# A change to a kernel

A Trainium2 kernel in Tile for eight cores. Each change is traced through the code before it is run; then its result is given, and at the end why.

## The inputs

From the reference program:

~~~python
D_MODEL = 1024
BATCH = 1
SEQ = 2048
DEPTH = 1
N_MIXERS = 2
EPS = 1e-6
ATT_Q_HEADS = 16
ATT_KV_HEADS = 4
ATT_GROUP = ATT_Q_HEADS // ATT_KV_HEADS
ATT_HEAD_DIM = 64
WINDOW = 128
ATT_BLOCK = 128
REL_BUCKETS = 32
REL_MAX_DIST = 128
RET_HEADS = 4
RET_QK_DIM = D_MODEL // RET_HEADS
RET_V_DIM = 2 * RET_QK_DIM
RET_CHUNK = 128
ROPE_BASE = 10000.0
FFN_HIDDEN = -(-8 * D_MODEL // (3 * 256)) * 256
kernel_name = 'hybrid_swa_sink_retention_encoder'
_drawn_inputs = setup_float32
def setup_float32(seed: int = 0) -> dict:
    key = jax.random.key(0)
    ks = jax.random.split(key, 20)
    D = D_MODEL
    n_att = (DEPTH + N_MIXERS - 1) // N_MIXERS
    n_ret = DEPTH // N_MIXERS
    f32 = jnp.float32
    def w(k, shape, fan_in, scale=1.0):
        return jax.random.normal(k, shape, f32) * (scale * fan_in ** -0.5)
    att_qkv_w = (ATT_Q_HEADS + 2 * ATT_KV_HEADS) * ATT_HEAD_DIM
    ret_in_w = 2 * RET_HEADS * RET_QK_DIM + 2 * RET_HEADS * RET_V_DIM
    gam = 1.0 - np.exp(np.linspace(math.log(1 / 32), math.log(1 / 512), RET_HEADS))
    base_logit = jnp.asarray(np.log(gam / (1.0 - gam)), f32)
    return {
        'x': jax.random.normal(ks[0], (BATCH, SEQ, D), f32),
        'c': jax.random.normal(ks[1], (BATCH, D), f32),
        'rel_bias': jax.random.normal(ks[2], (REL_BUCKETS, ATT_Q_HEADS), f32) * 0.5,
        'att_w_qkv': w(ks[3], (n_att, D, att_qkv_w), D),
        'att_w_o': w(ks[4], (n_att, ATT_Q_HEADS * ATT_HEAD_DIM, D), ATT_Q_HEADS * ATT_HEAD_DIM),
        'att_sink': jax.random.normal(ks[5], (n_att, ATT_Q_HEADS), f32),
        'ret_w_in': w(ks[6], (n_ret, D, ret_in_w), D),
        'ret_w_o': w(ks[7], (n_ret, RET_HEADS * RET_V_DIM, D), RET_HEADS * RET_V_DIM),
        'ret_decay_fwd': base_logit[None] + 0.1 * jax.random.normal(ks[8], (n_ret, RET_HEADS), f32),
        'ret_decay_bwd': base_logit[None] + 0.1 * jax.random.normal(ks[9], (n_ret, RET_HEADS), f32),
        'ada_w': w(ks[10], (DEPTH, D, 6 * D), D, 0.5),
        'ada_b': 0.02 * jax.random.normal(ks[11], (DEPTH, 6 * D), f32),
        'mix_norm_pre': 1.0 + 0.05 * jax.random.normal(ks[12], (DEPTH, D), f32),
        'mix_norm_post': 1.0 + 0.05 * jax.random.normal(ks[13], (DEPTH, D), f32),
        'ffn_norm_pre': 1.0 + 0.05 * jax.random.normal(ks[14], (DEPTH, D), f32),
        'ffn_norm_post': 1.0 + 0.05 * jax.random.normal(ks[15], (DEPTH, D), f32),
        'ffn_w_in': w(ks[16], (DEPTH, D, 2 * FFN_HIDDEN), D),
        'ffn_w_out': w(ks[17], (DEPTH, FFN_HIDDEN, D), FFN_HIDDEN),
    }
def setup_float32(seed=0):
    import zlib
    import numpy as np
    out = dict(_drawn_inputs(seed))
    spreads = {}
    factors = {'att_sink': 8.0,
     'mix_norm_pre': 4.959,
     'mix_norm_post': 3.444,
     'ffn_norm_pre': 3.089,
     'ffn_norm_post': 4.093}
    for name, (base, spread) in spreads.items():
        noise = np.random.default_rng([zlib.crc32(name.encode()), seed]).standard_normal(out[name].shape)
        drawn = base * np.exp(spread * noise) if base else spread * noise
        out[name] = __import__('jax').numpy.asarray(drawn.astype(out[name].dtype))
    for name, factor in factors.items():
        out[name] = (out[name] * factor).astype(out[name].dtype)
    return out
def setup_inputs():
    return {k: jnp.asarray(v).astype(jnp.bfloat16) for k, v in setup_float32(0).items()}
~~~

## The kernel

This version passes the check below. Lines that stand in the diff are not repeated here, as marked.

~~~python
import math
# ... lines 2 to 7 stand in the diff
ALU = mybir.AluOpType
ACTF = mybir.ActivationFunctionType
GROUPS = [list(range(8))]
# ... lines 11 to 16 stand in the diff
        rel = r - 255
        n = abs(rel)
        nb, max_exact = 16, 8
        nf = np.float32(max(n, 1))
        large = max_exact + int(
            np.float32(np.log(nf / np.float32(max_exact))) / np.float32(math.log(128 / max_exact)) * np.float32(nb - max_exact)
        )
        large = min(large, nb - 1)
        t[(nb if rel > 0 else 0) + (n if n < max_exact else large), r] = 1.0
        if n > 128:
            t[32, r] = NEG
    return t
def kernel(tc, ins, outs):
    nc = tc.nc
    x = ins["x"][0]
    out = outs[0][0]
    wqkv = ins["att_w_qkv"][0]
    wo = ins["att_w_o"][0]
    adaw = ins["ada_w"][0]
    win = ins["ffn_w_in"][0]
    wout = ins["ffn_w_out"][0]
    onehot_d = nc.inline_tensor(_bucket_table(), name="bucket_onehot")
    edge = np.zeros((8, 2), np.float32)
    edge[0, 0] = 8 * NEG
    edge[7, 1] = 8 * NEG
    edge_d = nc.inline_tensor(edge, name="edge_mask")
    ident_d = nc.inline_tensor(np.eye(128, dtype=np.float32), name="ident128")
    pid = nc.partition_id()
    from contextlib import ExitStack
    with ExitStack() as es:
        const = es.enter_context(tc.sbuf_pool(name="const", bufs=1))
        wpool = es.enter_context(tc.sbuf_pool(name="wts", bufs=12))
        act = es.enter_context(tc.sbuf_pool(name="act", bufs=1))
        work = es.enter_context(tc.sbuf_pool(name="work", bufs=2))
        dram = es.enter_context(tc.tile_pool(name="dram", bufs=1, space=bass.MemoryType.DRAM))
# ... lines 52 to 144 stand in the diff
        nc.vector.tensor_copy(ident16[:], ident_f[:])
        flip = const.tile([128, 128], BF16, name="flip")
        nc.vector.tensor_copy(flip[:], ident_f[:, ::-1])
        th = const.tile([128, 8], F32, name="th")
        nc.scalar.activation(th[:], c_sb[:], ACTF.Tanh, scale=0.5)
        cu = const.tile([128, 8], F32, name="cu")
# ... lines 151 to 156 stand in the diff
        m1s = const.tile([1, 256], F32, name="m1s")
        nc.vector.tensor_copy(m1s[:], m1p[0:1, 0:256])
        m1 = const.tile([8, 256], F32, name="m1")
        with tc.collective(replica_groups=GROUPS, shared_outs=[m1[:]], sems=1) as cc:
# ... lines 161 to 176 stand in the diff
        nc.vector.tensor_copy(ncol[:], nps[:])
        nc.vector.tensor_tensor(m1[:], m1[:], ab1[:], ALU.add)
        t1 = psT.tile([128, 2, 8], F32, name="t1", tag="t")
        for h in range(2):
            nc.tensor.transpose(t1[:, h, :], m1[:, h * 128 : (h + 1) * 128], ident_f[0:8, 0:8])
        sh1 = const.tile([128, 8], F32, name="sh1")
        a1 = const.tile([128, 8], F32, name="a1")
        nc.vector.tensor_copy(sh1[:].rearrange("p (r h) -> p r h", h=2), t1[:, :, 0:4].rearrange("p h r -> p r h"))
        nc.vector.scalar_tensor_tensor(
            a1[:].rearrange("p (r h) -> p r h", h=2),
            t1[:, :, 4:8].rearrange("p h r -> p r h"),
            1.0,
            ncol[:, 0:8].rearrange("p (r h) -> p r h", h=2),
# ... lines 190 to 237 stand in the diff
        t2 = psT.tile([128, 4, 8], F32, name="t2", tag="t")
        for q in range(4):
            nc.tensor.transpose(t2[:, q, :], m2[:, q * 128 : (q + 1) * 128], ident_f[0:8, 0:8])
        sh2 = const.tile([128, 8], F32, name="sh2")
        a2 = const.tile([128, 8], F32, name="a2")
        nc.vector.tensor_copy(sh2[:].rearrange("p (r q) -> p r q", q=4), t2[:, :, 2:4].rearrange("p q r -> p r q"))
        nc.vector.scalar_tensor_tensor(
            a2[:].rearrange("p (r q) -> p r q", q=4),
            t2[:, :, 4:6].rearrange("p q r -> p r q"),
            1.0,
            ncol[:, 8:16].rearrange("p (r q) -> p r q", q=4),
            ALU.add,
            ALU.mult,
        )
        G = []
        for i, (r0, nm) in enumerate(((0, "mix_norm_post"), (6, "ffn_norm_post"))):
            g = act.tile([128, 1024], F32, name=f"G{i}")
            nc.gpsimd.dma_start(
                out=g[:], in_=md[r0 : r0 + 2, :].rearrange("r n -> (r n)").partition_broadcast(128)
            )
            npb = b2k("npb")
            nc.gpsimd.dma_start(out=npb[:], in_=ins[nm][0].partition_broadcast(128))
# ... lines 260 to 299 stand in the diff
        def attention(b):
# ... lines 301 to 360 stand in the diff
                junk = b2k("junk")
                nc.scalar.activation(junk[:, 0:512], ps2[i][:], ACTF.Square, accum_out=sq[:, i : i + 1])
            s = work.tile([128, 1], F32, name="sq1", bufs=4)
            nc.vector.tensor_tensor(s[:], sq[:, 0:1], sq[:, 1:2], ALU.add)
            return rstd_of(s[:], name)
        x2 = [act.tile([128, 1024], F32, name=f"x2_{b}") for b in range(2)]
        h2T, gT = [None, None], [None, None]
        def attn_out(b):
            ps2 = [psG.tile([128, 512], F32, name="pso", tag="g") for _ in range(2)]
            for k in range(8):
                for i in range(2):
                    wv = wot[k // 4][:].rearrange("p (k n) -> p k n", k=4)
                    nc.tensor.matmul(
                        ps2[i][:], aT[b][:, k, :], wv[:, k % 4, i * 512 : (i + 1) * 512],
# ... lines 375 to 380 stand in the diff
                nc.vector.tensor_tensor(x2[b][:, sl], x2[b][:, sl], xs[:, b, sl], ALU.add)
            ssq = work.tile([128, 1], F32, name="ssq", bufs=8)
# ... lines 383 to 390 stand in the diff
            h2T[b] = act.tile([128, 8, 128], BF16, name=f"h2T{b}", tag=f"ah{b}")
            for k in range(8):
                dst = h2T[b][:, k, :]
                if k % 2 == 0:
                    nc.vector.tensor_scalar(dst, tp[:, k, :], a2[:, k : k + 1], sh2[:, k : k + 1], ALU.mult, ALU.add)
                else:
                    nc.scalar.activation(
                        dst, tp[:, k, :], ACTF.Identity, bias=sh2[:, k : k + 1], scale=a2[:, k : k + 1]
                    )
        def ffn_in(b):
            gT[b] = act.tile([128, 22, 128], BF16, name=f"gT{b}", tag=f"hg{b}")
            for f in range(11):
                v = wit[f][:].rearrange("p (k s n) -> p k s n", k=8, s=2)
                ps = psG.tile([128, 4, 128], F32, name="psf", tag="g")
                for m in range(4):
                    for k in range(8):
                        nc.tensor.matmul(
                            ps[:, m, :],
                            v[:, k, m // 2, (m % 2) * 128 : (m % 2) * 128 + 128],
                            h2T[b][:, k, :],
                            start=k == 0,
                            stop=k == 7,
                        )
                t = work.tile([128, 2, 128], F32, name="tanh", bufs=2)
                nc.scalar.activation(t[:], ps[:, 0:2, :], ACTF.Tanh, scale=0.5)
                u = work.tile([128, 2, 128], F32, name="u", bufs=2)
                nc.vector.scalar_tensor_tensor(u[:], t[:], 1.0, ps[:, 0:2, :], ALU.add, ALU.mult)
# ... lines 418 to 423 stand in the diff
            for k in range(22):
                for i in range(2):
                    n = 4 if k < 20 else 2
                    wv = wut[k // 4][:, : n * 1024].rearrange("p (k n) -> p k n", k=n)
                    nc.tensor.matmul(
                        ps2[i][:], gT[b][:, k, :], wv[:, k % 4, i * 512 : (i + 1) * 512],
                        start=k == 0, stop=k == 21,
                    )
            r = ssq_psum(ps2, "ry")
            mine[b] = b2k(f"mine{b}")
            for i in range(2):
                sl = slice(i * 512, (i + 1) * 512)
                tmp = work.tile([128, 512], F32, name="tmp", tag="f2k", bufs=3)
# ... lines 437 to 457 stand in the diff
        gather(1)
~~~

## The check

Each version is built for the chip and then run in the instruction-level simulator with its race detector on. The run must end, and the outputs must be finite and agree with the reference within bounds. A version can fail by a data race, a semaphore race, a deadlock, NaN or inf, wrong values, a read of memory that it has not written, or a refusal by the build. The simulator fills memory that was never written with NaN and refuses most reads of bytes that still belong to an earlier tile. Tile gives a tile its slot at its first write; tiles of one tag take their slots in the order in which the code first writes them, while other ready work may be reordered; a deadlock over slots is found when the kernel is built.

## Change 1, to the kernel above

~~~diff
--- before.py
+++ after.py
@@ -2,6 +2,12 @@
 import numpy as np
 import concourse.bass as bass
 from concourse import mybir
+from concourse.libnrt import (
+    PhysicalAddress,
+    get_dma_mask_from_physical,
+    logical_to_physical_core_id,
+)
+from concourse.libnrt import TRN2_NUM_CORES_PER_NODE as NODE
 F32 = mybir.dt.float32
 BF16 = mybir.dt.bfloat16
 F16 = mybir.dt.float16
@@ -11,6 +17,12 @@
 NEG = -1e30
 def input_shard_spec():
     return {}
+def _to_root(arm):
+    me = arm.logical % 8
+    phys = [logical_to_physical_core_id(arm.logical - me + r, arm.node_id_4, trn_type="TRN2") for r in range(8)]
+    masks = [get_dma_mask_from_physical(p, phys[0]) for p in phys]
+    total = sum(bin(m).count("1") for m in masks[1:])
+    return me, total, PhysicalAddress.from_phys(phys[0]), masks[me]
 def _bucket_table():
     t = np.zeros((33, 512), np.float32)
     for r in range(512):
@@ -52,93 +64,52 @@
         psS = es.enter_context(tc.psum_pool(name="psS", bufs=2))
         psT = es.enter_context(tc.psum_pool(name="psT", bufs=2))
         psG = es.enter_context(tc.psum_pool(name="psG", bufs=4))
+        def b2k(name, dt=BF16):
+            return work.tile([128, 1024], dt, name=name, tag="b2k", bufs=8)
+        def wtile(name):
+            return wpool.tile([128, 4096], BF16, name=name, tag="w")
         c_sb = const.tile([128, 8], BF16, name="c_sb")
         nc.sync.dma_start(out=c_sb[:], in_=ins["c"][0].rearrange("(p j) -> p j", j=8))
-        aw1_t = wpool.tile([128, 4096], BF16, name="aw1", tag="w")
+        aw1_t = wtile("aw1")
         aw1 = aw1_t[:, 0:2048].rearrange("p (j n) -> p j n", j=8)
         nc.sync.dma_start(
             out=aw1, in_=adaw[:, bass.ds(pid * 256, 256)].rearrange("(p j) n -> p j n", j=8)
         )
-        def b2k(name, dt=BF16):
-            return work.tile([128, 1024], dt, name=name, tag="b2k", bufs=8)
-        xs = act.tile([128, 2, 1024], BF16, name="xs")
+        rb = const.tile([33, 16], BF16, name="rb")
+        nc.vector.memset(rb[32:33, :], 1.0)
+        nc.scalar.dma_start(out=rb[0:32, :], in_=ins["rel_bias"][:, :])
+        oh_f = work.tile([33, 512], F32, name="oh_f", tag="f2k", bufs=3)
+        nc.scalar.dma_start(out=oh_f[:], in_=onehot_d[:, :])
         ident_f = const.tile([128, 128], F32, name="ident_f")
         nc.scalar.dma_start(out=ident_f[:], in_=ident_d[:, :])
+        xs = act.tile([128, 2, 1024], BF16, name="xs")
         nc.sync.dma_start(
             out=xs[:], in_=x[bass.ds(pid * 256, 256), :].rearrange("(t p) d -> p t d", p=128)
         )
         xl, xr = b2k("xl"), b2k("xr")
-        nc.scalar.dma_start(out=xl[:], in_=x[bass.ds(((pid + 7) % 8) * 256 + 128, 128), :])
-        nc.scalar.dma_start(out=xr[:], in_=x[bass.ds(((pid + 1) % 8) * 256, 128), :])
+        nc.sync.dma_start(out=xl[:], in_=x[bass.ds(((pid + 7) % 8) * 256 + 128, 128), :])
+        nc.sync.dma_start(out=xr[:], in_=x[bass.ds(((pid + 1) % 8) * 256, 128), :])
         xslot = [xl[:], xs[:, 1, :], xs[:, 0, :], xr[:]]
-        def wtile(name):
-            return wpool.tile([128, 4096], BF16, name=name, tag="w")
-        wkv = wtile("wkv")
-        wkv_v = wkv[:].rearrange("p (k n) -> p k n", k=8)
-        nc.sync.dma_start(out=wkv_v, in_=wqkv[:, 1024:1536].rearrange("(k p) n -> p k n", p=128))
         nrow = const.tile([16, 128], BF16, name="nrow")
         nc.scalar.dma_start(out=nrow[0:8, :], in_=ins["mix_norm_pre"][0].rearrange("(k p) -> k p", p=128))
         nc.scalar.dma_start(out=nrow[8:16, :], in_=ins["ffn_norm_pre"][0].rearrange("(k p) -> k p", p=128))
         ab1 = const.tile([8, 256], BF16, name="ab1")
         nc.scalar.dma_start(out=ab1[:], in_=ins["ada_b"][0][0:2048].rearrange("(r n) -> r n", r=8))
-        ab2 = const.tile([8, 512], BF16, name="ab2")
-        nc.scalar.dma_start(out=ab2[:], in_=ins["ada_b"][0][2048:6144].rearrange("(r n) -> r n", r=8))
-        rb = const.tile([33, 16], BF16, name="rb")
-        nc.vector.memset(rb[32:33, :], 1.0)
-        nc.scalar.dma_start(out=rb[0:32, :], in_=ins["rel_bias"][:, :])
-        oh_f = work.tile([33, 512], F32, name="oh_f", tag="f2k", bufs=3)
-        nc.scalar.dma_start(out=oh_f[:], in_=onehot_d[:, :])
         edge_sb = const.tile([128, 2], F32, name="edge_sb")
-        nc.gpsimd.dma_start(out=edge_sb[:], in_=edge_d[bass.ds(pid, 1), :].rearrange("o n -> (o n)").partition_broadcast(128))
+        nc.gpsimd.dma_start(
+            out=edge_sb[:], in_=edge_d[bass.ds(pid, 1), :].rearrange("o n -> (o n)").partition_broadcast(128)
+        )
         sink_b = const.tile([128, 16], BF16, name="sink_b")
         nc.gpsimd.dma_start(out=sink_b[:], in_=ins["att_sink"][0].partition_broadcast(128))
-        wq = []
-        for i in range(2):
-            t = wtile(f"wq{i}")
-            nc.sync.dma_start(
-                out=t[:].rearrange("p (k n) -> p k n", k=4),
-                in_=wqkv[i * 512 : (i + 1) * 512, 0:1024].rearrange("(k p) n -> p k n", p=128),
-            )
-            wq.append(t)
-        wqp = []
-        for i in range(2):
-            t = wtile(f"wqp{i}")
-            dv = t[:].rearrange("p (k a g h d) -> p (k a) g h d", k=4, a=2, h=2, g=4)
-            sv = wq[i][:].rearrange("p (k a h g d) -> p (k a) h g d", k=4, a=2, h=2, g=4)
-            for h in range(2):
-                nc.vector.tensor_copy(dv[:, :, :, h, :], sv[:, :, h, :, :])
-            wqp.append(t)
-        aw2 = wtile("aw2")[:].rearrange("p (j n) -> p j n", j=8)
-        nc.sync.dma_start(
-            out=aw2, in_=adaw[:, bass.ds(pid * 512 + 2048, 512)].rearrange("(p j) n -> p j n", j=8)
-        )
-        wot = []
-        for i in range(2):
-            t = wtile(f"wo{i}")
-            nc.sync.dma_start(
-                out=t[:].rearrange("p (k n) -> p k n", k=4),
-                in_=wo[i * 512 : (i + 1) * 512, :].rearrange("(k p) n -> p k n", p=128),
-            )
-            wot.append(t)
-        wit = []
-        for f in range(11):
-            t = wtile(f"wi{f}")
-            v = t[:].rearrange("p (k s n) -> p k s n", k=8, s=2)
-            for s in range(2):
-                c0 = s * 2816 + f * 256
-                nc.sync.dma_start(
-                    out=v[:, :, s, :], in_=win[:, c0 : c0 + 256].rearrange("(k p) n -> p k n", p=128)
-                )
-            wit.append(t)
-        wut = []
-        for i in range(6):
-            n = 4 if i < 5 else 2
-            t = wtile(f"wu{i}")
-            nc.sync.dma_start(
-                out=t[:, : n * 1024].rearrange("p (k n) -> p k n", k=n),
-                in_=wout[i * 512 : i * 512 + n * 128, :].rearrange("(k p) n -> p k n", p=128),
-            )
-            wut.append(t)
+        oh = const.tile([33, 512], BF16, name="oh")
+        nc.vector.tensor_copy(oh[:], oh_f[:])
+        bvp = psG.tile([128, 4, 16], F32, name="bvp", tag="g")
+        for j in range(4):
+            nc.tensor.matmul(bvp[:, j, :], oh[:, j * 128 : (j + 1) * 128], rb[:], start=True, stop=True)
+        bvs = const.tile([128, 4, 16], BF16, name="bvs")
+        nc.vector.tensor_scalar(bvs[:], bvp[:], 8.0, None, ALU.mult)
+        bvd = dram.tile([512, 16], BF16, name="bvd")
+        nc.scalar.dma_start(out=bvd[:].rearrange("(j p) h -> p j h", p=128), in_=bvs[:])
         ident = const.tile([128, 128], BF16, name="ident")
         nc.vector.tensor_copy(ident[:], ident_f[:])
         ident16 = const.tile([128, 128], F16, name="ident16")
@@ -151,6 +122,14 @@
         nc.vector.scalar_tensor_tensor(cu[:], th[:], 1.0, c_sb[:], ALU.add, ALU.mult)
         cact = const.tile([128, 8], F16, name="cact")
         nc.vector.tensor_scalar(cact[:], cu[:], 0.5, None, ALU.mult)
+        mhalf = const.tile([128, 1], F32, name="mhalf")
+        nc.vector.memset(mhalf[:], -0.5)
+        def rstd_of(ssq, name):
+            r = work.tile([128, 1], F32, name=name, tag="rstd", bufs=8)
+            v = work.tile([128, 1], F32, name=name + "v", tag="rstd", bufs=8)
+            nc.vector.tensor_scalar(v[:], ssq, 1024 * 1e-6, None, ALU.add)
+            nc.gpsimd.tensor_tensor(r[:], v[:], mhalf[:], ALU.pow)
+            return r
         m1p = psG.tile([128, 512], F32, name="m1p", tag="g")
         for j in range(8):
             nc.tensor.matmul(m1p[0:1, 0:256], cact[:, j : j + 1], aw1[:, j, :], start=j == 0, stop=j == 7)
@@ -161,16 +140,80 @@
             (recv,) = cc.sems
             inc = cc.remote_dma_broadcast_einops(m1[:], m1s[:], remote_sem=recv, repeat="R p f -> S (R p) f")
             cc.wait_inc(recv, inc, acquire=[m1[:]])
-        m2p = psG.tile([128, 512], F32, name="m2p", tag="g")
-        for j in range(8):
-            nc.tensor.matmul(m2p[0:1, :], cact[:, j : j + 1], aw2[:, j, :], start=j == 0, stop=j == 7)
-        m2s = const.tile([1, 512], F32, name="m2s")
-        nc.vector.tensor_copy(m2s[:], m2p[0:1, :])
-        m2 = const.tile([8, 512], F32, name="m2")
-        with tc.collective(replica_groups=GROUPS, shared_outs=[m2[:]], sems=1) as cc:
-            (recv,) = cc.sems
-            inc = cc.remote_dma_broadcast_einops(m2[:], m2s[:], remote_sem=recv, repeat="R p f -> S (R p) f")
-            cc.wait_inc(recv, inc, acquire=[m2[:]])
+        sent1 = cc.last_trigger
+        def load(out_, in_, eng=None, gate=False):
+            d = (eng or nc.sync).dma_start(out=out_, in_=in_)
+            if gate:
+                tc.add_manual_dep(d.ins, sent1.ins.name, mybir.DependencyInfo(mybir.DependencyClass.Sync, mybir.DependencyReason.DATA))
+            return d
+        wkv = wtile("wkv")
+        wkv_v = wkv[:].rearrange("p (k n) -> p k n", k=8)
+        load(wkv_v, wqkv[:, 1024:1536].rearrange("(k p) n -> p k n", p=128), gate=True)
+        wq = []
+        for i in range(2):
+            t = wtile(f"wq{i}")
+            load(
+                t[:].rearrange("p (k n) -> p k n", k=4),
+                wqkv[i * 512 : (i + 1) * 512, 0:1024].rearrange("(k p) n -> p k n", p=128),
+            )
+            wq.append(t)
+        bias = act.tile([128, 5, 128, 16], BF16, name="bias")
+        for i, j0 in ((3, 0), (1, 256), (2, 128)):
+            load(bias[:, i, :, :], bass.AP(bvd[:].tensor, bvd[:].offset + j0 * 16, [[16, 128], [1, 2048]]).rearrange("p (k h) -> p k h", h=16))
+        nc.gpsimd.tensor_scalar(bias[:, 0, :, :], bias[:, 3, :, :], edge_sb[:, 0:1], None, ALU.add)
+        nc.gpsimd.tensor_scalar(bias[:, 4, :, :], bias[:, 1, :, :], edge_sb[:, 1:2], None, ALU.add)
+        wqp = []
+        for i in range(2):
+            t = wtile(f"wqp{i}")
+            dv = t[:].rearrange("p (k a g h d) -> p (k a) g h d", k=4, a=2, h=2, g=4)
+            sv = wq[i][:].rearrange("p (k a h g d) -> p (k a) h g d", k=4, a=2, h=2, g=4)
+            for h in range(2):
+                nc.vector.tensor_copy(dv[:, :, :, h, :], sv[:, :, h, :, :])
+            wqp.append(t)
+        aw2 = wtile("aw2")[:].rearrange("p (j n) -> p j n", j=8)
+        load(aw2, adaw[:, bass.ds(pid * 512 + 2048, 512)].rearrange("(p j) n -> p j n", j=8))
+        ab2 = const.tile([8, 512], BF16, name="ab2")
+        load(ab2[:], ins["ada_b"][0][2048:6144].rearrange("(r n) -> r n", r=8))
+        wot = []
+        for i in range(2):
+            t = wtile(f"wo{i}")
+            load(
+                t[:].rearrange("p (k n) -> p k n", k=4),
+                wo[i * 512 : (i + 1) * 512, :].rearrange("(k p) n -> p k n", p=128),
+            )
+            wot.append(t)
+        wit = []
+        for f in range(11):
+            t = wtile(f"wi{f}")
+            v = t[:].rearrange("p (k s n) -> p k s n", k=8, s=2)
+            for s in range(2):
+                c0 = s * 2816 + f * 256
+                load(v[:, :, s, :], win[:, c0 : c0 + 256].rearrange("(k p) n -> p k n", p=128))
+            wit.append(t)
+        wut = []
+        for i in range(6):
+            n = 4 if i < 5 else 2
+            t = wtile(f"wu{i}")
+            load(
+                t[:, : n * 1024].rearrange("p (k n) -> p k n", k=n),
+                wout[i * 512 : i * 512 + n * 128, :].rearrange("(k p) n -> p k n", p=128),
+            )
+            wut.append(t)
+        hT = act.tile([128, 8, 512], F16, name="hT", tag="hg0")
+        for t in (2, 1, 0, 3):
+            ssq = work.tile([128, 1], F32, name="ssq", bufs=8)
+            junk = b2k("junk")
+            nc.scalar.activation(junk[:], xslot[t], ACTF.Square, accum_out=ssq[:])
+            r = rstd_of(ssq[:], "rx")
+            xn = b2k("xn", F16)
+            nc.vector.tensor_scalar(xn[:], xslot[t], r[:], 32.0, ALU.mult, ALU.mult)
+            tp = psT.tile([128, 8, 128], F16, name="tp", tag="t")
+            for k in range(8):
+                nc.tensor.transpose(tp[:, k, :], xn[:, k * 128 : (k + 1) * 128], ident16[:])
+            if t % 2:
+                nc.vector.tensor_copy(hT[:, :, t * 128 : (t + 1) * 128], tp[:])
+            else:
+                nc.scalar.copy(hT[:, :, t * 128 : (t + 1) * 128], tp[:])
         nps = psT.tile([128, 16], BF16, name="nps", tag="t")
         nc.tensor.transpose(nps[:], nrow[:], ident[0:16, 0:16])
         ncol = const.tile([128, 16], F32, name="ncol")
@@ -190,48 +233,53 @@
             ALU.add,
             ALU.mult,
         )
-        mhalf = const.tile([128, 1], F32, name="mhalf")
-        nc.vector.memset(mhalf[:], -0.5)
-        def rstd_of(ssq, name):
-            r = work.tile([128, 1], F32, name=name, tag="rstd", bufs=8)
-            v = work.tile([128, 1], F32, name=name + "v", tag="rstd", bufs=8)
-            nc.vector.tensor_scalar(v[:], ssq, 1024 * 1e-6, None, ALU.add)
-            nc.gpsimd.tensor_tensor(r[:], v[:], mhalf[:], ALU.pow)
-            return r
-        hT = act.tile([128, 8, 512], F16, name="hT", tag="hg0")
-        for t in (2, 1, 0, 3):
-            ssq = work.tile([128, 1], F32, name="ssq", bufs=8)
-            junk = b2k("junk")
-            nc.scalar.activation(junk[:], xslot[t], ACTF.Square, accum_out=ssq[:])
-            r = rstd_of(ssq[:], "rx")
-            xn = b2k("xn", F16)
-            nc.vector.tensor_scalar(xn[:], xslot[t], r[:], 32.0, ALU.mult, ALU.mult)
-            tp = psT.tile([128, 8, 128], F16, name="tp", tag="t")
+        for k in range(8):
+            nc.vector.tensor_scalar(hT[:, k, :], hT[:, k, :], a1[:, k : k + 1], sh1[:, k : k + 1], ALU.mult, ALU.add)
+        kT = act.tile([128, 2, 512], F16, name="kT")
+        vv = act.tile([128, 4, 256], BF16, name="vv")
+        qT = act.tile([128, 2, 4, 256], F16, name="qT")
+        for pr in range(2):
+            ps = psG.tile([128, 512], F32, name="psk", tag="g")
             for k in range(8):
-                nc.tensor.transpose(tp[:, k, :], xn[:, k * 128 : (k + 1) * 128], ident16[:])
-            for k in range(8):
-                dst = hT[:, k, t * 128 : (t + 1) * 128]
-                if k % 2 == 0:
-                    nc.vector.tensor_scalar(dst, tp[:, k, :], a1[:, k : k + 1], sh1[:, k : k + 1], ALU.mult, ALU.add)
-                else:
-                    nc.scalar.activation(
-                        dst, tp[:, k, :], ACTF.Identity, bias=sh1[:, k : k + 1], scale=a1[:, k : k + 1]
-                    )
-        oh = const.tile([33, 512], BF16, name="oh")
-        nc.vector.tensor_copy(oh[:], oh_f[:])
-        bvp = psG.tile([128, 512], F32, name="bvp", tag="g")
-        nc.tensor.matmul(bvp[0:16, :], rb[:], oh[:], start=True, stop=True)
-        bvs = const.tile([16, 512], BF16, name="bvs")
-        nc.vector.tensor_scalar(bvs[:], bvp[0:16, :], 8.0, None, ALU.mult)
-        bvd = dram.tile([16, 512], BF16, name="bvd")
-        nc.scalar.dma_start(out=bvd[:], in_=bvs[:])
-        bias = act.tile([128, 16, 5, 128], BF16, name="bias")
-        base = bvd[:]
-        for i, j0 in enumerate((0, 256, 128, 0, 256)):
-            toep = bass.AP(base.tensor, base.offset + j0, [[1, 128], [512, 16], [1, 128]])
-            (nc.scalar if i % 2 else nc.sync).dma_start(out=bias[:, :, i, :], in_=toep)
-        for i, e in ((0, 0), (4, 1)):
-            nc.gpsimd.tensor_scalar(bias[:, :, i, :], bias[:, :, i, :], edge_sb[:, e : e + 1], None, ALU.add)
+                nc.tensor.matmul(
+                    ps[:], wkv_v[:, k, pr * 128 : (pr + 1) * 128], hT[:, k, :], start=k == 0, stop=k == 7
+                )
+            nc.scalar.copy(kT[:, pr, :], ps[:])
+        for t2_ in range(2):
+            ps = psG.tile([128, 2, 256], F32, name="psv", tag="g")
+            for u in range(2):
+                t = t2_ * 2 + u
+                for k in range(8):
+                    nc.tensor.matmul(
+                        ps[:, u, :],
+                        hT[:, k, t * 128 : (t + 1) * 128],
+                        wkv_v[:, k, 256:512],
+                        start=k == 0,
+                        stop=k == 7,
+                    )
+            nc.vector.tensor_copy(vv[:, t2_ * 2 : t2_ * 2 + 2, :], ps[:])
+        def q_proj(pr, g2):
+            ps = psG.tile([128, 2, 256], F32, name="psq", tag="g")
+            for u in range(2):
+                g = g2 * 2 + u
+                for k in range(8):
+                    w = wqp[k // 4][:].rearrange("p (k a g n) -> p k a g n", k=4, a=2, g=4)
+                    nc.tensor.matmul(
+                        ps[:, u, :], w[:, k % 4, pr, g, :], hT[:, k, 128:384], start=k == 0, stop=k == 7
+                    )
+            nc.vector.tensor_copy(qT[:, pr, g2 * 2 : g2 * 2 + 2, :], ps[:, :, ::-1])
+        q_proj(0, 0)
+        q_proj(0, 1)
+        m2p = psG.tile([128, 512], F32, name="m2p", tag="g")
+        for j in range(8):
+            nc.tensor.matmul(m2p[0:1, :], cact[:, j : j + 1], aw2[:, j, :], start=j == 0, stop=j == 7)
+        m2s = const.tile([1, 512], F32, name="m2s")
+        nc.vector.tensor_copy(m2s[:], m2p[0:1, :])
+        m2 = const.tile([8, 512], F32, name="m2")
+        with tc.collective(replica_groups=GROUPS, shared_outs=[m2[:]], sems=1) as cc:
+            (recv,) = cc.sems
+            inc = cc.remote_dma_broadcast_einops(m2[:], m2s[:], remote_sem=recv, repeat="R p f -> S (R p) f")
+            cc.wait_inc(recv, inc, acquire=[m2[:]])
         nc.vector.tensor_tensor(m2[:], m2[:], ab2[:], ALU.add)
         md = dram.tile([8, 512], F32, name="md")
         nc.scalar.dma_start(out=md[:], in_=m2[:])
@@ -260,40 +308,6 @@
             nc.gpsimd.tensor_tensor(g[:], g[:], npb[:], ALU.mult)
             nc.gpsimd.tensor_scalar(g[:], g[:], 32.0, None, ALU.mult)
             G.append(g)
-        kT = act.tile([128, 2, 512], F16, name="kT")
-        vv = act.tile([128, 4, 256], BF16, name="vv")
-        qT = act.tile([128, 2, 4, 256], F16, name="qT")
-        for pr in range(2):
-            ps = psG.tile([128, 512], F32, name="psk", tag="g")
-            for k in range(8):
-                nc.tensor.matmul(
-                    ps[:], wkv_v[:, k, pr * 128 : (pr + 1) * 128], hT[:, k, :], start=k == 0, stop=k == 7
-                )
-            nc.scalar.copy(kT[:, pr, :], ps[:])
-        for t2_ in range(2):
-            ps = psG.tile([128, 2, 256], F32, name="psv", tag="g")
-            for u in range(2):
-                t = t2_ * 2 + u
-                for k in range(8):
-                    nc.tensor.matmul(
-                        ps[:, u, :],
-                        hT[:, k, t * 128 : (t + 1) * 128],
-                        wkv_v[:, k, 256:512],
-                        start=k == 0,
-                        stop=k == 7,
-                    )
-            nc.vector.tensor_copy(vv[:, t2_ * 2 : t2_ * 2 + 2, :], ps[:])
-        for pr in range(2):
-            for g2 in range(2):
-                ps = psG.tile([128, 2, 256], F32, name="psq", tag="g")
-                for u in range(2):
-                    g = g2 * 2 + u
-                    for k in range(8):
-                        w = wqp[k // 4][:].rearrange("p (k a g n) -> p k a g n", k=4, a=2, g=4)
-                        nc.tensor.matmul(
-                            ps[:, u, :], w[:, k % 4, pr, g, :], hT[:, k, 128:384], start=k == 0, stop=k == 7
-                        )
-                nc.vector.tensor_copy(qT[:, pr, g2 * 2 : g2 * 2 + 2, :], ps[:, :, ::-1])
         nsink = const.tile([128, 16], F32, name="nsink")
         nc.vector.tensor_scalar(nsink[:], sink_b[:], -1.0, None, ALU.mult)
         aT = [act.tile([128, 8, 128], BF16, name=f"aT{b}", tag=f"ah{b}") for b in range(2)]
@@ -301,60 +315,86 @@
             nmax = work.tile([128, 16], F32, name="nmax")
             ssum = work.tile([128, 16], F32, name="ssum")
             an = b2k("an")[:].rearrange("p (h d) -> p h d", h=16)
-            for half8 in range(2):
-                pv = psG.tile([128, 8, 64], F32, name="pv", tag="g")
-                for g in range(4):
-                    for hf in range(2):
-                        pr = half8
-                        kv = pr * 2 + hf
-                        h = kv * 4 + g
-                        s = psS.tile([128, 384], F32, name="s", tag="s")
-                        nc.tensor.matmul(
-                            s[:],
-                            qT[hf * 64 : hf * 64 + 64, pr, g, b * 128 : (b + 1) * 128],
-                            kT[hf * 64 : hf * 64 + 64, pr, b * 128 : b * 128 + 384],
-                            start=True,
-                            stop=True,
+            order = [(pr, g, hf) for pr in range(2) for g in range(4) for hf in range(2)]
+            ps, ptss, pvs = {}, {}, {}
+            def scores(i):
+                pr, g, hf = order[i]
+                h = (pr * 2 + hf) * 4 + g
+                s = psS.tile([128, 384], F32, name="s", tag="s")
+                nc.tensor.matmul(
+                    s[:],
+                    qT[hf * 64 : hf * 64 + 64, pr, g, b * 128 : (b + 1) * 128],
+                    kT[hf * 64 : hf * 64 + 64, pr, b * 128 : b * 128 + 384],
+                    start=True,
+                    stop=True,
+                )
+                nl = work.tile([128, 384], F32, name="nl", tag="f2k", bufs=3)
+                nc.vector.tensor_tensor_reduce(
+                    nl[:].rearrange("p (j k) -> p j k", j=3),
+                    s[:].rearrange("p (j k) -> p j k", j=3),
+                    bias[:, 2 * b : 2 * b + 3, :, h],
+                    -0.125,
+                    nsink[:, h : h + 1],
+                    ALU.add,
+                    ALU.min,
+                    nmax[:, h : h + 1],
+                )
+                p = work.tile([128, 384], BF16, name="p", bufs=3)
+                nc.scalar.activation(
+                    p[:], nl[:], ACTF.Exp, bias=nmax[:, h : h + 1], scale=-1.0, accum_out=ssum[:, h : h + 1]
+                )
+                ps[i] = p
+            def turn(i):
+                p = ps.pop(i)
+                pt = psT.tile([128, 3, 128], BF16, name="pt", tag="t")
+                for j in range(3):
+                    nc.tensor.transpose(pt[:, j, :], p[:, j * 128 : (j + 1) * 128], ident[:])
+                pts = work.tile([128, 3, 128], BF16, name="pts", bufs=3)
+                if i % 2 == 0:
+                    nc.vector.tensor_copy(pts[:], pt[:])
+                else:
+                    nc.scalar.copy(pts[:], pt[:])
+                ptss[i] = pts
+            def weigh(i):
+                pr, g, hf = order[i]
+                kv = pr * 2 + hf
+                if i % 8 == 0:
+                    pvs[pr] = psG.tile([128, 8, 64], F32, name="pv", tag="g")
+                pts = ptss.pop(i)
+                for j in range(3):
+                    nc.tensor.matmul(
+                        pvs[pr][:, hf * 4 + g, :],
+                        pts[:, j, :],
+                        vv[:, b + j, kv * 64 : (kv + 1) * 64],
+                        start=j == 0,
+                        stop=j == 2,
+                    )
+                if i % 8 == 7:
+                    hs = slice(pr * 8, pr * 8 + 8)
+                    es_ = work.tile([128, 8], F32, name="es")
+                    nc.vector.tensor_tensor(es_[:], nmax[:, hs], nsink[:, hs], ALU.subtract)
+                    nc.scalar.activation(es_[:], es_[:], ACTF.Exp)
+                    nc.vector.tensor_tensor(es_[:], es_[:], ssum[:, hs], ALU.add)
+                    rin = work.tile([128, 8], F32, name="rin")
+                    nc.vector.reciprocal(rin[:], es_[:])
+                    nc.vector.tensor_tensor(
+                        an[:, hs, :], pvs[pr][:], rin[:].unsqueeze(2).to_broadcast([128, 8, 64]), ALU.mult
+                    )
+            for i in range(16 + 4):
+                if i < 16:
+                    scores(i)
+                if 0 <= i - 2 < 16:
+                    turn(i - 2)
+                if 0 <= i - 3 < 16:
+                    weigh(i - 3)
+                if i == 19:
+                    at = psT.tile([128, 8, 128], BF16, name="at", tag="t")
+                    for k in range(8):
+                        nc.tensor.transpose(
+                            at[:, k, :], an[:, 2 * k : 2 * k + 2, :].rearrange("p a d -> p (a d)"), flip[:]
                         )
-                        nl = work.tile([128, 384], F32, name="nl", tag="f2k", bufs=3)
-                        nc.vector.tensor_tensor_reduce(
-                            nl[:], s[:], bias[:, h, 2 * b : 2 * b + 3, :].rearrange("p j k -> p (j k)"), -0.125, nsink[:, h : h + 1], ALU.add, ALU.min,
-                            nmax[:, h : h + 1],
-                        )
-                        p = work.tile([128, 384], BF16, name="p", bufs=3)
-                        nc.scalar.activation(
-                            p[:], nl[:], ACTF.Exp, bias=nmax[:, h : h + 1], scale=-1.0, accum_out=ssum[:, h : h + 1]
-                        )
-                        pt = psT.tile([128, 3, 128], BF16, name="pt", tag="t")
-                        for j in range(3):
-                            nc.tensor.transpose(pt[:, j, :], p[:, j * 128 : (j + 1) * 128], ident[:])
-                        pts = work.tile([128, 3, 128], BF16, name="pts", bufs=3)
-                        if hf == 0:
-                            nc.vector.tensor_copy(pts[:], pt[:])
-                        else:
-                            nc.scalar.copy(pts[:], pt[:])
-                        for j in range(3):
-                            nc.tensor.matmul(
-                                pv[:, hf * 4 + g, :],
-                                pts[:, j, :],
-                                vv[:, b + j, kv * 64 : (kv + 1) * 64],
-                                start=j == 0,
-                                stop=j == 2,
-                            )
-                hs = slice(half8 * 8, half8 * 8 + 8)
-                es_ = work.tile([128, 8], F32, name="es")
-                nc.vector.tensor_tensor(es_[:], nmax[:, hs], nsink[:, hs], ALU.subtract)
-                nc.scalar.activation(es_[:], es_[:], ACTF.Exp)
-                nc.vector.tensor_tensor(es_[:], es_[:], ssum[:, hs], ALU.add)
-                rin = work.tile([128, 8], F32, name="rin")
-                nc.vector.reciprocal(rin[:], es_[:])
-                nc.vector.tensor_tensor(
-                    an[:, hs, :], pv[:], rin[:].unsqueeze(2).to_broadcast([128, 8, 64]), ALU.mult
-                )
-            at = psT.tile([128, 8, 128], BF16, name="at", tag="t")
-            for k in range(8):
-                nc.tensor.transpose(at[:, k, :], an[:, 2 * k : 2 * k + 2, :].rearrange("p a d -> p (a d)"), flip[:])
-            nc.scalar.copy(aT[b][:], at[:])
+                    nc.scalar.copy(aT[b][:], at[:])
+                yield
         def ssq_psum(ps2, name):
             sq = work.tile([128, 2], F32, name="sq", bufs=4)
             for i in range(2):
@@ -375,6 +415,7 @@
                         start=k == 0, stop=k == 7,
                     )
             r = ssq_psum(ps2, "ro")
+            yield
             for i in range(2):
                 sl = slice(i * 512, (i + 1) * 512)
                 nc.vector.scalar_tensor_tensor(x2[b][:, sl], ps2[i][:], r[:], G[0][:, sl], ALU.mult, ALU.mult)
@@ -383,8 +424,10 @@
             junk = b2k("junk")
             nc.scalar.activation(junk[:], x2[b][:], ACTF.Square, accum_out=ssq[:])
             r = rstd_of(ssq[:], "r2")
+            yield
             xn = b2k("xn", F16)
             nc.vector.tensor_scalar(xn[:], x2[b][:], r[:], 32.0, ALU.mult, ALU.mult)
+            yield
             tp = psT.tile([128, 8, 128], F16, name="tp", tag="t")
             for k in range(8):
                 nc.tensor.transpose(tp[:, k, :], xn[:, k * 128 : (k + 1) * 128], ident16[:])
@@ -418,6 +461,7 @@
                 nc.vector.scalar_tensor_tensor(
                     gT[b][:, 2 * f : 2 * f + 2, :], u[:], 0.5, ps[:, 2:4, :], ALU.mult, ALU.mult
                 )
+                yield
         mine = [None, None]
         def ffn_out(b):
             ps2 = [psG.tile([128, 512], F32, name="psy", tag="g") for _ in range(2)]
@@ -437,21 +481,57 @@
                 nc.vector.scalar_tensor_tensor(tmp[:], ps2[i][:], r[:], G[1][:, sl], ALU.mult, ALU.mult)
                 nc.vector.tensor_tensor(mine[b][:, sl], tmp[:], x2[b][:, sl], ALU.add)
         def gather(b):
-            every = dram.tile([8, 128, 1024], BF16, name=f"every{b}")
-            with tc.collective(replica_groups=GROUPS, shared_outs=[every[:]], sems=1) as cc:
+            ev = [wtile(f"ev{b}{i}") for i in range(2)]
+            rows = out.rearrange("(r t p) d -> t r p d", r=8, t=2)[b]
+            with tc.collective(replica_groups=GROUPS, shared_outs=[e[:] for e in ev], sems=1) as cc:
                 (recv,) = cc.sems
-                inc = cc.remote_dma_broadcast_einops(
-                    every[:], mine[b][:], remote_sem=recv, repeat="R p f -> S R p f"
-                )
-                cc.wait_inc(recv, inc, acquire=[every[:]])
-            ov = out.rearrange("(r t p) d -> t r p d", r=8, t=2)[b]
-            nc.sync.dma_start(out=ov, in_=every[:])
-        attention(0)
-        attn_out(0)
-        attention(1)
-        attn_out(1)
-        ffn_in(0)
-        ffn_in(1)
+                for arm in tc.SwitchCoreId([mybir.EngineType.Pool, mybir.EngineType.SP], n=512):
+                    me, total, root, mask = _to_root(arm)
+                    if me:
+                        cc.remote_dma(
+                            ev[me // 4][:, (me % 4) * 1024 : (me % 4 + 1) * 1024],
+                            mine[b][:],
+                            remote_sem=recv,
+                            pid=root.pnc,
+                            routing_id=root.rid,
+                            dma_engine_mask=mask,
+                        )
+                    else:
+                        nc.sync.dma_start(out=rows[0], in_=mine[b][:])
+                        cc.wait_entry_barrier(synchronizes=[e[:] for e in ev])
+                        cc.wait_inc(recv, total, acquire=[e[:] for e in ev])
+                        for i in range(2):
+                            lo = 1 - i
+                            nc.sync.dma_start(
+                                out=rows[i * 4 + lo : i * 4 + 4].rearrange("r p d -> p r d"),
+                                in_=ev[i][:, lo * 1024 :].rearrange("p (r d) -> p r d", d=1024),
+                            )
+        def run(gen, n):
+            for _ in range(n):
+                next(gen, None)
+        def finish(gen):
+            for _ in gen:
+                pass
+        at0, at1 = attention(0), attention(1)
+        f0, f1 = ffn_in(0), ffn_in(1)
+        run(at0, 4)
+        q_proj(1, 0)
+        run(at0, 4)
+        q_proj(1, 1)
+        finish(at0)
+        run(at1, 3)
+        for _ in attn_out(0):
+            run(at1, 2)
+        o1 = attn_out(1)
+        for f in range(11):
+            run(f0, 1)
+            if f < 6:
+                run(at1, 2)
+            else:
+                finish(at1)
+                run(o1, 1)
+        finish(o1)
+        finish(f1)
         ffn_out(0)
         gather(0)
         ffn_out(1)
~~~

### Trace

1. Hunks, in the diff's order.
- Imports; new `_to_root`, which returns rank, `total`, root address and DMA mask.
- Start: `aw1`, `rel_bias` and the one-hot load first. `xl`, `xr` move to the sync queue. The bias table `bvp` becomes `[128, 4, 16]`, `bvd` becomes `[512, 16]`.
- `mhalf`, `rstd_of` move up.
- After the first collective: `load`, with one manual dependency on `sent1`. All weight tiles but `aw1` load there. `bias` becomes `[128, 5, 128, 16]`. `hT` is filled unmodulated.
- `hT` is scaled in place; `kT`, `vv` and half of `qT` come before the second collective.
- Attention, `attn_out`, `ffn_in` become generators. Tags `s`, `t`, `g`, `f2k`, `b2k` interleave.
- `gather` writes into SBUF tiles `ev` (tag `w`) of rank 0 only, and a driver interleaves the generators.

2. Are names defined before use? `b2k` and `wtile` precede `aw1_t = wtile("aw1")`. `rstd_of` precedes the `hT` loop. `ident16` is written before its transposes, and `nc.vector.tensor_copy(ident[:], ident_f[:])` follows the `ident_f` load. `a1` and `sh1` are computed in the block just above the in-place loop. No dangling name.

3. Does the new bias hold the same values? Matmul j contracts 33 rows of `oh[:, j*128:(j+1)*128]` with `rb`, giving `bvs[p, j, h]` for r = 128j+p. Row `(j p)` of `bvd` is r. The read has offset j0*16 and pattern `[[16, 128], [1, 2048]]`, so element (q, k, h) is row j0+q+k, column h. The old pattern gave `[h, j0+q+k]`. Largest index: (256+127)*16+2047 = 8175, below 8192. Slots: 3 from 0, 1 from 256, 2 from 128; slot 0 = slot 3 + edge 0, slot 4 = slot 1 + edge 1. The old list `(0, 256, 128, 0, 256)` with edges at 0 and 4 gives the same five. Identical table.

4. Do four `start=True` matmuls in the `bvp` bank harm each other? Each is a complete single-matmul group on its own 16 columns. The Trainium skill's page on PSUM says the flag clears status bits over the bank, not data. Nothing accumulates later, so all four survive.

5. Operand legality of the score reduction: `nl` and `s` as `[128, 3, 128]`, `bias[:, 2 * b : 2 * b + 3, :, h]` as `[128, 3, 128]` with step 16 elements. One input is in PSUM, one in SBUF; two free dims. For b = 0 it reads slots 0,1,2; for b = 1 slots 2,3,4, as before. Legal shapes, slower stride only.

6. In-place `hT`: `tensor_scalar(hT[:, k, :], hT[:, k, :], ...)` has exactly the same input and output pattern, so no partial overlap. Row k covers all four t ranges, written by VectorE for t = 1, 3 and ScalarE for t = 2, 0. Tile orders those through SBUF. The copy of `tp` into `hT`, both fp16, adds no rounding. `tp` and `xn` are fp16 on both sides of the transpose.

7. Attention pipeline by hand. Iteration 0: `scores(0)`. Iteration 2: `scores(2)`, `turn(0)`. Iteration 3: `scores(3)`, `turn(1)`, `weigh(0)`. At iteration i the tile `p[i]` needs a fourth-oldest slot: `p[i-3]` was read by `turn` in iteration i-1, so 3 buffers suffice. `pts` has two live. Iteration 18: `weigh(15)`; iteration 19: the `at` transposes. `pvs[0]` closes at i = 10 (`weigh(7)`) and `pvs[1]` opens at i = 11. Inside a `pv` bank, each group runs j = 0,1,2 without another group between, so `start` never breaks an open sum.

8. Is `qT` ready? `run(at0, 4)` twice covers iterations 0 to 7, with pr = 0, from `q_proj(0, 0)` and `q_proj(0, 1)`. Iteration 8 needs pr = 1; `q_proj(1, 0)` and `q_proj(1, 1)` come before `finish(at0)`. Every read is preceded by its write.

9. Driver counts. `at1`: 3, then three yields of `attn_out(0)` give 6, total 9; f = 0..5 give 12, total 21, and the generator has 20 steps. So `aT[1]` exists before `o1` first runs at f = 6. `o1` has three yields, finishing on the fourth call, f = 9. `f1` starts after `finish(o1)`, so `h2T[1]` is set.

10. Could tag `g` (4 banks) deadlock? `at0` holds one `pv` while each `psq` passes. `attn_out(0)` holds two `pso`, then `at1` iteration 3 takes `pv`: three. `pso` is released after the first yield. At f = 6, `psf` plus two `pso`; at f = 7 another `psf`, at most four, and the `pso` readers need no new `g` bank. `ffn_out` takes pairs. `t` holds two, each copied out at once. No cycle.

11. Tag `w`, 12 slots. Order: aw1, wkv, wq0-1, wqp0-1, aw2, wo0-1, wi0-10, wu0-5, ev. `wi3` needs aw1's slot; `wi10`, the 20th tile, needs `wo0`, whose last reader is `attn_out(1)` at f = 6. That point needs only wi0 to wi6, of which wi3 to wi6 take the slots of aw1, wkv, wq0 and wq1. All free earlier, wq's readers being the `wqp` copies. wi7 can take aw2's slot; wi8 and wi9 wait for `wqp`, last read by `q_proj(1, 1)`. `wu1` waits for wi0's read in `f1`, which needs only loaded weights. `ev` takes slots of finished `wi`. The sync queue advances.

12. Tags `hg0`, `ah`: `gT[0]` reuses `hT`, whose last reader is `q_proj(1, 1)`; `h2T[b]` reuses `aT[b]` after `attn_out(b)`'s matmuls. `b2k`: eight slots; `xl`, `xr`, then junk/xn pairs wrap onto finished junk. Closed.

13. Space: `bias` stays 20,480 bytes, `bvs` shrinks, `ev` shares `w`. Growth is none.

14. `gather`. Rank me writes columns (me % 4)*1024 of `ev[me // 4]`. The root reads `ev[0][:, 1024:]` to rows 1..3 and all of `ev[1]` to rows 4..7, with rank 0's own rows straight from `mine[b]`. The unwritten first 1024 columns are never read. Is `ev` still holding weights when a sender writes? The collective declares it in `shared_outs`, and the root has `wait_entry_barrier`; the sender side's wait is inside `cc.remote_dma`, not shown. `total` sums mask bits of seven senders, and the root waits for all of them before reading. That a remote DMA adds one per mask engine is consistent with the skill's DMA page, where every participating engine posts +1.

15. Ranks 1 to 7 no longer write `out`. Whether their copies are compared is not printed; the deliberate root path suggests one output is read. The `mine` read and Pool order do not form a cross-core cycle: gather 0 depends on nothing in gather 1.

16. Weighing: slots, banks, indices and generator counts all close. The riskiest new access is the remote write into recycled `w` slots on rank 0, closed by `shared_outs` with `cc.wait_inc(recv, total, ...)`. Remaining doubt is the semaphore total and the root-only output. A pass is forecast.

Verdict before the run: it passes the check (chance of passing: 74 in 100).

### Result

The version failed with a semaphore race.

~~~text
concourse.bass_interp.WorkerRaceCondition: Worker process crashed during simulation: 4 (exit code 1), 5 (exit code 1), 6 (exit code 1), 7 (exit code 1), 8 (exit code 1)
Worker 4 raised bass_rust.SemaphoreRace: core 6 (I-2936) increments semaphore 255:monotonic_255 from 50 to 52 and is ordered neither after Pool (I-2113)'s wait for it >= 48 nor after core 3 (I-2099) (incremented it to 34), core 4 (I-2099) (incremented it to 36), core 5 (I-2099) (incremented it to 38), core 6 (I-2099) (incremented it to 40), core 0 (I-2099) (incremented it to 42), core 7 (I-2099) (incremented it to 44), core 1 (I-2099) (incremented it to 46), core 2 (I-2099) (incremented it to 48), which that wait counted: on hardware it may land first and be what that wait saw instead.
(The other workers' errors are in this exception's `raised`, and on stderr.)
~~~

## Trying a fix

One core's Pool wait I-2113 for 48 counted I-2099 from all eight cores, each adding 2 (34 to 48); core 6's I-2936 then makes it 52. Two per core gives 16 per collective, so 48 is likely the third ready barrier, `gather(0)`, and I-2936 the ready signal of `gather(1)`. Before, `gather(0)` was a broadcast: each core received a push from every peer, issued past that peer's barrier. Now ranks 1 to 7 only `cc.remote_dma` to the root and receive nothing, so nothing orders their next ready signal after peers' third wait, nor after third increments on other cores. The first two collectives still broadcast. A repair must order the fourth signal or remove it; carrying both halves in one collective removes it without extra traffic.

~~~diff
--- before.py
+++ after.py
@@ -481,30 +481,33 @@
                 nc.vector.scalar_tensor_tensor(tmp[:], ps2[i][:], r[:], G[1][:, sl], ALU.mult, ALU.mult)
                 nc.vector.tensor_tensor(mine[b][:, sl], tmp[:], x2[b][:, sl], ALU.add)
-        def gather(b):
-            ev = [wtile(f"ev{b}{i}") for i in range(2)]
-            rows = out.rearrange("(r t p) d -> t r p d", r=8, t=2)[b]
-            with tc.collective(replica_groups=GROUPS, shared_outs=[e[:] for e in ev], sems=1) as cc:
+        def gather():
+            ev = [[wtile(f"ev{b}{i}") for i in range(2)] for b in range(2)]
+            rows = out.rearrange("(r t p) d -> t r p d", r=8, t=2)
+            with tc.collective(replica_groups=GROUPS, shared_outs=[e[:] for pair in ev for e in pair], sems=1) as cc:
                 (recv,) = cc.sems
                 for arm in tc.SwitchCoreId([mybir.EngineType.Pool, mybir.EngineType.SP], n=512):
                     me, total, root, mask = _to_root(arm)
                     if me:
-                        cc.remote_dma(
-                            ev[me // 4][:, (me % 4) * 1024 : (me % 4 + 1) * 1024],
-                            mine[b][:],
-                            remote_sem=recv,
-                            pid=root.pnc,
-                            routing_id=root.rid,
-                            dma_engine_mask=mask,
-                        )
+                        for b in range(2):
+                            cc.remote_dma(
+                                ev[b][me // 4][:, (me % 4) * 1024 : (me % 4 + 1) * 1024],
+                                mine[b][:],
+                                remote_sem=recv,
+                                pid=root.pnc,
+                                routing_id=root.rid,
+                                dma_engine_mask=mask,
+                            )
                     else:
-                        nc.sync.dma_start(out=rows[0], in_=mine[b][:])
-                        cc.wait_entry_barrier(synchronizes=[e[:] for e in ev])
-                        cc.wait_inc(recv, total, acquire=[e[:] for e in ev])
-                        for i in range(2):
-                            lo = 1 - i
-                            nc.sync.dma_start(
-                                out=rows[i * 4 + lo : i * 4 + 4].rearrange("r p d -> p r d"),
-                                in_=ev[i][:, lo * 1024 :].rearrange("p (r d) -> p r d", d=1024),
-                            )
+                        for b in range(2):
+                            nc.sync.dma_start(out=rows[b][0], in_=mine[b][:])
+                        cc.wait_entry_barrier(synchronizes=[e[:] for pair in ev for e in pair])
+                        cc.wait_inc(recv, 2 * total, acquire=[e[:] for pair in ev for e in pair])
+                        for b in range(2):
+                            for i in range(2):
+                                lo = 1 - i
+                                nc.sync.dma_start(
+                                    out=rows[b][i * 4 + lo : i * 4 + 4].rearrange("r p d -> p r d"),
+                                    in_=ev[b][i][:, lo * 1024 :].rearrange("p (r d) -> p r d", d=1024),
+                                )
         def run(gen, n):
             for _ in range(n):
@@ -534,5 +537,4 @@
         finish(f1)
         ffn_out(0)
-        gather(0)
         ffn_out(1)
-        gather(1)
+        gather()
~~~

Only three collectives remain, so no fourth ready signal can reach the semaphore after the wait for 48. All fourteen sends feed one root wait of `2 * total`, leaving no uncounted remote increment. Four `ev` tiles fit the twelve `w` slots, and `mine[0]` keeps its `b2k` slot through `ffn_out(1)`. Remaining risks are two sends in one arm, the doubled padding at the join, and the root-only output, which has not been compared yet. A pass is more likely than not. Chance of passing: 76 in 100.

The patched version passed the check.

The pass confirms that three collectives run clean and that the doubled total matches the sends; it was not run on a chip. This is a cure: the fourth round is gone. Given up is the first gather's place before `ffn_out(1)`. "A repair must order the fourth signal or remove it" is too narrow: counting that round on another semaphore would also do.

## Why change 1 failed

The rule is the message's: an increment that a wait did not count must be ordered after that wait or after the increments it counted. Before the change both gathers pushed from every core to every core, and that version passed. How a receipt there ordered a later signal is not printed.

The message says that on hardware the uncounted increment may land first, and then a wait for 48 could pass before every core's third signal had arrived. No printed run shows such an early landing: the checker reports the missing order whichever way the increments land.

The trace in hindsight. Step 14 went wrong. It checked `cc.wait_inc(recv, total, ...)` and left the entry barrier at "the sender side's wait is inside `cc.remote_dma`", without asking which counter the next `gather` would signal. Step 15 considered only whether the gathers form a cycle: "gather 0 depends on nothing in gather 1". The hazard lies in the other direction: nothing holds a core's signal for gather 1 until the other cores' barrier waits in gather 0 are over, or until the increments that those waits count have landed.

The printed code showed the missing order, though not that the two collectives share one barrier counter, which only the message tells: `sems=1` gives each collective its own `recv`, `cc.wait_entry_barrier` shows a separate barrier, `gather(0)` and `gather(1)` run in sequence, and the `else` arm alone receives.

The count `total` in step 14 was not the fault: the patched version passed with `2 * total` for two sends per core.

Step 16 was wrong too in calling the remote write into recycled `w` slots closed by `shared_outs` with `cc.wait_inc(recv, total, ...)`: that call holds the root's later accesses of `ev`, not the senders' writes into it, so the guard of the earlier weights is the entry barrier, and step 16 left that barrier out of its remaining doubts. Its doubt over the root-only output is answered by the pass. The slot and generator counts of steps 7, 9 and 11 hold on recount.

To carry over. When an all-to-all collective becomes a gather to one core and is used twice in a row, check what orders each core's next entry-barrier increment after every other core's previous barrier wait, or after the increments which that wait counted, apart from the data semaphore.
